# A change to a kernel

A Trainium2 kernel in raw Bass. Each change is traced through the code before it is run; then its result is given, and at the end why.

## The inputs

From the reference program:

~~~python
D_MODEL = 1024
BATCH = 1
SEQ = 512
DEPTH = 1
D_MIX = D_MODEL
ATTN_HEAD_DIM = 64
ATTN_HEADS = (D_MIX // 2) // ATTN_HEAD_DIM
ATTN_KV_HEADS = 2
ATTN_WIDTH = ATTN_HEADS * ATTN_HEAD_DIM
ATTN_KV_WIDTH = ATTN_KV_HEADS * ATTN_HEAD_DIM
WINDOW = 128
BLOCK = 128
ROPE_THETA = 10000.0
GLA_HEADS = 4
GLA_WIDTH = D_MIX - ATTN_WIDTH
GLA_DV = GLA_WIDTH // GLA_HEADS
GLA_DK = GLA_DV // 2
GLA_QK_WIDTH = GLA_HEADS * GLA_DK
GLA_GATE_RANK = 16
GLA_GATE_TAU = 16.0
GLA_CHUNK = 64
D_FF = 2816
PLE_DIM = 256
EPS = 1e-6
IN_SIZES = (ATTN_WIDTH, ATTN_KV_WIDTH, ATTN_KV_WIDTH,
            GLA_QK_WIDTH, GLA_QK_WIDTH, GLA_WIDTH, GLA_GATE_RANK, GLA_WIDTH)
D_IN = sum(IN_SIZES)
DEPTH_2 = 2
MEM_LEN = 256
BLOCK_Q = 128
CONV_W = 3
CONV_CH = D_MODEL // 2
DIFF_HEADS = 4
DIFF_HEAD_DIM = 64
DIFF_V_DIM = 2 * DIFF_HEAD_DIM
DIFF_QK = DIFF_HEADS * 2 * DIFF_HEAD_DIM
DIFF_WIDTH = DIFF_HEADS * DIFF_V_DIM
EVEN_IN = 3 * CONV_CH + 2 * DIFF_QK + DIFF_WIDTH
SB_HEADS = 16
def setup_inputs(seed=0):
    out = dict(first_inputs(seed))
    for name, value in second_inputs(seed + 1).items():
        if name != "x":
            out[name + "_2"] = value
    return out
def setup_inputs(seed=0):
    import zlib
    import numpy as np
    out = dict(_drawn_inputs(seed))
    spreads = {}
    factors = {'q_norm': 8.0,
     'k_norm': 7.386,
     'attn_sinks': 8.0,
     'ple_gate_norm': 4.704,
     'norm_xattn_2': 8.0,
     'norm_mem_2': 8.0,
     'norm_ffn_2': 3.997,
     'even_q_gain_2': 7.149,
     'even_k_gain_2': 7.4,
     'even_subln_2': 6.174,
     'x_q_gain_2': 8.0,
     'x_k_gain_2': 8.0}
    for name, (base, spread) in spreads.items():
        noise = np.random.default_rng([zlib.crc32(name.encode()), seed]).standard_normal(out[name].shape)
        drawn = base * np.exp(spread * noise) if base else spread * noise
        out[name] = __import__('jax').numpy.asarray(drawn.astype(out[name].dtype))
    for name, factor in factors.items():
        out[name] = (out[name] * factor).astype(out[name].dtype)
    return out
~~~

## The kernel

This version passes the check below. Parts that the changes do not touch are left out, as marked.

~~~python
from contextlib import ExitStack
import concourse.bass as bass
import numpy as np
from concourse import mybir
P = 128
SEQ = 512
D = 1024
KT = D // P
DFF = 2816
FT = DFF // P
EPS = 1e-6
NEG = -1e30
TILES = 16
SLAB = TILES * P
NB = SEQ // P
# ... lines 16 to 23 left out
MLP_SLABS = sum(GROUPS) + DOWN * len(GROUPS)
MIX1_SLABS = 10
MIX1_FIRST = 6
# ... lines 27 to 31 left out
AT_MIX1 = AT_MLP1 + MLP_SLABS
# ... lines 33 to 41 left out
SLABS = AT_CONV1 + MLP_SLABS
PIECES = 4
TRI = 10 * P
FAR = 3 * P
# ... lines 46 to 52 stand in the diff
CROSS_ITEMS = [(h, half) for h in range(4) for half in range(2)]
SQUARES_MIX1 = 4 + 1 + 4
SQUARES_EVEN = 4 + 4 + 4
SQUARES_CROSS = KT + KT
# ... lines 57 to 95 left out
    def done(self, sem):
        k = sem.name
        self.n[k] = self.n.get(k, 0) + 1
        self.eng.wait_ge(sem, self.i * self.per.get(k, 0) + self.n[k])
# ... lines 100 to 107 left out
def build(nc, wstream, gains, conv_w, lam_in, base, rope, later, gla_masks, alibi, gate_up,
          x_in, p_in, mem_in, out):
    ctx = ExitStack()
    with ctx:
        def sb(name, shape, dt=FP32, scope=ctx):
            return scope.enter_context(nc.sbuf_tensor(name, shape, dt))
        def sem(name):
            return ctx.enter_context(nc.semaphore(name))
# ... lines 116 to 120 left out
        op_hi = sb("op_hi", [P, KT, SEQ], FP32R)
        op_lo = sb("op_lo", [P, KT, SEQ], FP32R)
# ... lines 123 to 127 left out
        ident, ones, halves = cbase[:, 0, :], cbase[:, 1, :], cbase[:, 2, :]
# ... lines 129 to 134 left out
        sq = sb("sq", [P, 2, SEQ])
# ... lines 136 to 141 left out
        sums = sb("sums", [P, SEQ])
        tmp = sb("tmp", [P, SEQ])
        ident_r = sb("ident_r", [P, P], FP32R)
        neg_sinks = sb("neg_sinks", [P, 8])
        def gcol(name, k=0, n=1):
            return g_sb[:, GAIN[name] + k:GAIN[name] + k + n]
# ... lines 148 to 159 left out
        with ExitStack() as s:
            m1_gq = sb("m1_gq", [P, 2, SEQ], FP32, s)
            m1_gk = sb("m1_gk", [P, 2, SEQ], FP32, s)
            m1_gv = sb("m1_gv", [P, NB, SEQ], FP32, s)
            m1_gog = sb("m1_gog", [P, 4, SEQ], FP32, s)
            m1_b = sb("m1_b", [P, 2, SEQ], FP32, s)
            m1_q = sb("m1_q", [P, 4, SEQ], FP32, s)
            m1_la = sb("m1_la", [P, 2, SEQ], FP32, s)
            gl_end = sb("gl_end", [P, 2, NB], FP32, s)
            with ExitStack() as t:
                m1_gup = sb("m1_gup", [16, 2, P], FP32, t)
                m1_k = sb("m1_k", [P, SEQ], FP32, t)
                m1_band = sb("m1_band", [P, 2 * P], FP32R, t)
                m1_v = sb("m1_v", [P, NB, P], FP32, t)
# ... lines 174 to 179 stand in the diff
                gl_state = sb("gl_state", [P, NB - 1, 2, P], FP32, t)
                gl_a = sb("gl_a", [P, 2, 8, P], FP32, t)
                gl_pad = sb("gl_pad", [P, 2 * P], FP32, t)
                gl_mask = sb("gl_mask", [P, (MASKED - 1) * P // 4], FP32, t)
        with ExitStack() as s:
            pl_g = sb("pl_g", [P, 2, SEQ], FP32, s)
        with ExitStack() as s:
# ... lines 187 to 189 left out
            ev_v = sb("ev_v", [P, NB, SEQ], FP32, s)
# ... lines 191 to 212 left out
        ps = ctx.enter_context(nc.psum_tensor("ps", [P, 8, SEQ], FP32))
# ... lines 214 to 221 left out
        slab_done = sem("slab_done")
        acc_free = sem("acc_free")
# ... lines 224 to 242 left out
        rs_ready = sem("rs_ready")
        rs_used = sem("rs_used")
        v_step = sem("v_step")
# ... lines 246 to 250 left out
        pt_ready = sem("pt_ready")
        pt_copied = sem("pt_copied")
        pv_ready = sem("pv_ready")
        ident_ready = sem("ident_ready")
        band_ready = sem("band_ready")
# ... lines 256 to 261 stand in the diff
        silu_ready = sem("silu_ready")
        gl_e_ready = sem("gl_e_ready")
        gl_x_ready = sem("gl_x_ready")
        gl_kend_ready = sem("gl_kend_ready")
# ... lines 266 to 296 left out
        aux = {k: sem("landed_" + k) for k in
# ... lines 298 to 313 left out
        def acc_rows(c):
            b = pair_of(c)
            return ps[:, b:b + 2, :].rearrange("p b (r n) -> p (b r) n", r=2)
# ... lines 317 to 324 left out
        def gl_decay(l):
            return m1_la if l % 2 else sq
        def gl_turned(t, n):
# ... lines 328 to 333 stand in the diff
            return 2 * (at % 2)
        rs_emb = rs[:, 0, :]
        def emb_bank(o):
            b = pair_of(AT_EMB)
            return ps[:, [b, b + 1, 5, 6, 7][o % 5], :]
        def query_bank(job):
            return 6 + job % 2
# ... lines 341 to 357 left out
        block = ctx.enter_context(nc.Block())
        @block.sync
        def _(sp):
            sp.dma_start(g_sb[:], gains).then_inc(gains_landed, 16)
            for q in range(4):
                sp.dma_start(piece_of_slab(w_raw[:, 0, :], q), piece_of_slab(wstream[0], q)
                             ).then_inc(piece_landed[0][q], 16)
                sp.dma_start(x[:, 2 * q:2 * q + 2, :].rearrange("p k n -> p (k n)"),
                             x_in[:, 2 * q * SEQ:(2 * q + 2) * SEQ]).then_inc(x_landed[q], 16)
            for q in range(PIECES):
                sp.dma_start(piece_of_slab(w_raw[:, 1, :], q), piece_of_slab(wstream[1], q)
                             ).then_inc(piece_landed[1][q], 16)
            sp.dma_start(cbase[:].rearrange("p a b -> p (a b)"), base).then_inc(base_landed, 16)
            pairs = (SLABS - 2) // 2
            with sp.Fori(0, pairs) as i:
                for c in range(2):
                    sp.wait_ge(w_ready, 2 * i + (c + 1))
                    sp.dma_start(w_raw[:, c, :],
                                 wstream[bass.ds(2 * i + (c + 2), 1)].rearrange("a p n -> (a p) n")
                                 ).then_inc(w_landed[c], 16)
            for s in range(2 + 2 * pairs, SLABS):
                sp.wait_ge(w_ready, s - 1)
                sp.dma_start(w_raw[:, s % 2, :], wstream[s]).then_inc(w_landed[s % 2], 16)
            for d in range(DOWN - 1):
                sp.wait_ge(acc_free, SLABS - DOWN + d + 3)
                sp.dma_start(out[:, 2 * d * SEQ:(2 * d + 2) * SEQ],
                             x[:, 2 * d:2 * d + 2, :].rearrange("p k n -> p (k n)")).then_inc(out_written, 16)
            for j in range(2):
                k = KT - 2 + j
                if j:
                    sp.wait_ge(acc_free, SLABS + 2)
                else:
# ... lines 390 to 405 stand in the diff
                    if pieces and k % 2 == 0:
                        if k < KT - 2:
                            pe.wait_ge(piece_ready, (PIECES - 1) * c + k // 2 + 1)
                        else:
# ... lines 410 to 416 stand in the diff
                        mm = mm_(o, w_lo[:, c % 4, w], hi[:, k, 0:cols], start=False, stop=(k == kt - 1))
# ... lines 418 to 435 stand in the diff
                bank = JOB_BANKS[n["job"] % 2] if bank is None else bank
                for k in range(tiles):
                    pe.wait_ge(sq_ready, n["sq"] + 1)
                    mm_(ps[:, bank, 0:cols], mat, sq[:, n["sq"] % 2, 0:cols],
                        start=(k == 0), stop=(k == tiles - 1)).then_inc(sq_summed, 1)
                    n["sq"] += 1
                n["job"] += 1
            def sum_rows(cols=SEQ, columns=True):
                n["xsq"] += KT
                pe.wait_ge(xsq_used, n["xsq"])
                if n["norm"]:
                    pe.wait_ge(rs_x_ready, n["norm"])
                if n["job"]:
                    pe.wait_ge(rs_ready, n["job"])
# ... lines 450 to 456 left out
            def sum_pair():
                pe.wait_ge(rs_ready, n["job"] - 1)
                n["pair"] += 1
                pe.wait_ge(sq_added, n["pair"])
# ... lines 461 to 464 left out
            def by_halves(c, kt, half, hi=h_hi, lo=h_lo, last=False):
                start_slab(c)
                for j in range(2):
# ... lines 468 to 474 left out
                    mm.then_inc(slab_done if j else half, 1)
            def embeddings(c):
                start_slab(c)
                pe.wait_ge(p_cut, 2)
                for o in range(KT):
# ... lines 480 to 486 left out
                    mm.then_inc(emb_done if o < KT - 1 else slab_done, 1)
            def mlp(at, emb=False):
                def up(c, off=0, wait=None, pieces=False):
                    to_features(c, off, wait=wait, pieces=pieces)
                def down(c, size, off, h, emb=False):
                    for d in range(DOWN):
                        if c + d == SLABS - 1:
                            by_halves(c + d, size, half_done)
                        else:
                            to_features(c + d, off, h_hi, h_lo, size, wait=(h_ready, h) if d == 0 else None)
                        if emb and d == 0:
                            sum_rows(columns=False)
                up(at, wait=(op_ready, n["op"]), pieces=(at == 0))
# ... lines 500 to 514 left out
            def project(at, memory=False, first=0):
                for d in range(first, DOWN):
                    to_features(at + d, wait=(op_ready, n["op"]) if d == 0 else None, last=(d == DOWN - 1))
# ... lines 518 to 520 left out
            def quarter_features(c, q, halves_first=False):
# ... lines 522 to 531 left out
                if q == 3:
                    mm.then_inc(slab_done, 1)
            def eighth_features(c, e):
# ... lines 535 to 542 left out
                if e == 7:
                    mm.then_inc(slab_done, 1)
            def eighth_positions(c, e):
                if e == 0:
                    start_slab(c)
                r = e // 2
                wh = w_hi[:, c % 4, :].rearrange("p (k n) -> p k n", k=KT)
                wl = w_lo[:, c % 4, :].rearrange("p (k n) -> p k n", k=KT)
                o = acc_rows(c)[:, r, :]
                for k in range(KT // 2 * (e % 2), KT // 2 * (e % 2 + 1)):
                    xh, xl = op_hi[:, k, r * P:(r + 1) * P], op_lo[:, k, r * P:(r + 1) * P]
                    mm_(o, xh, wh[:, k, :], start=(k == 0), stop=False)
                    mm_(o, xl, wh[:, k, :], start=False, stop=False)
                    mm = mm_(o, xh, wl[:, k, :], start=False, stop=(k == KT - 1))
                if e == 7:
                    mm.then_inc(slab_done, 1)
            def attention(slabs, items, score_parts, p_blocks, outputs, turn_banks, between, scored=None):
                i0, N, T = n["it"], len(items), len(turn_banks)
                pe.wait_ge(rs_used, n["job"])
                for i in range(N + 3):
# ... lines 563 to 574 left out
                    if 2 <= i <= N + 1:
                        pe.wait_ge(p_ready, i0 + i - 1)
                        if i == 2:
                            pe.wait_ge(acc_free, slabs + 2)
                        if i - 2 >= T:
                            pe.wait_ge(pt_copied, i0 + i - 1 - T)
                        for b, src in enumerate(p_blocks(i0 + i - 2, *items[i - 2])):
                            mm = nc.tensor.transpose(ps[:, turn_banks[(i - 2) % T], b * P:(b + 1) * P], src, ident)
                        mm.then_inc(pt_ready, 1)
                    if i >= 3:
                        pe.wait_ge(pt_copied, i0 + i - 2)
# ... lines 586 to 624 stand in the diff
                lo = max(b - 1, 0) * P
                w = (b + 1) * P - lo
# ... lines 627 to 634 stand in the diff
                return [m1_s[:, it % 3, j, a * P:(a + 1) * P] for j in range(2) for a in range(2 if b else 1)]
            def slide_out(it, t, b):
                w = 2 if b else 1
                if b == 0 and t >= 1:
                    pe.wait_ge(slide_copied, t)
                for a in range(w):
                    for j in range(2):
                        mm = mm_(ps[64 * j:64 * j + 64, 3, b * P:(b + 1) * P],
                                 m1_v[:, b - w + 1 + a, 64 * j:64 * j + 64],
# ... lines 644 to 650 stand in the diff
            attention(AT_MIX1 + MIX1_FIRST, SLIDE_ITEMS, slide_scores, slide_blocks, slide_out, [2],
                      slide_between)
            pe.wait_ge(slide_copied, 4)
            pe.wait_ge(e_ready, n["it"])
            def gl_products(l, beside):
                q, k = [(m1_gq, m1_gk), (gl_q, m1_la)][l] if l <= 1 else (gl_q, gl_k)
                if l > 0:
                    pe.wait_ge(gl_qk_ready, l)
                for bp in range(2):
# ... lines 660 to 663 left out
                    elif bp:
                        pe.wait_ge(gl_s_ready, NB - 1)
# ... lines 666 to 697 left out
            pe.wait_ge(acc_free, AT_MIX1 + MIX1_SLABS + 2)
# ... lines 699 to 715 left out
            def half_features(c, upper):
# ... lines 717 to 728 left out
                if upper:
                    mm.then_inc(slab_done, 1)
# ... lines 731 to 743 left out
            to_features(AT_PLE, wait=(op_ready, n["op"]))
# ... lines 745 to 750 left out
            for d in range(4):
                to_features(c + d, wait=(op_ready, n["op"]) if d == 0 else None)
# ... lines 753 to 776 left out
            def out_tile(c, k, first=False, last=False):
# ... lines 778 to 783 left out
                if last:
                    mm.then_inc(slab_done, 1)
            def head_sum(h):
                pe.wait_ge(sq_ready, n["sq"] + 1)
# ... lines 788 to 793 left out
            def diff_scored(i):
                if i in (8, 12):
                    head_sum(i // 4 - 2)
                elif i in (10, 14):
                    pe.wait_ge(rs_ready, n["job"])
# ... lines 799 to 831 left out
            def cross(at, layer):
# ... lines 833 to 835 left out
                def project_keys(h):
                    c = at + KEY_SLABS[h]
                    if h >= 2:
                        pe.wait_ge(rs_ready, n["job"] - (h == 3))
# ... lines 840 to 854 left out
                def project_values(h, rows=(0, 1)):
# ... lines 856 to 862 left out
                    wh = w_hi[:, c % 4, :].rearrange("p (k n) -> p k n", k=KT)
                    wl = w_lo[:, c % 4, :].rearrange("p (k n) -> p k n", k=KT)
                    for r in rows:
                        o = ps[:, values, r * 256:(r + 1) * 256]
                        for k in range(KT):
                            xh, xl = cr_mhi[:, k, r * P:(r + 1) * P], cr_mlo[:, k, r * P:(r + 1) * P]
# ... lines 869 to 979 left out
            def stick_exponent(t, u):
                pe.wait_ge(softplus_cut, 3 * t + u + 1)
                for j in range(2):
                    for kb in UNITS[u]:
                        z = block_at(kb)[1]
                        for b in range(kb, NB):
                            (of, at), w = block_at(b), SEQ - b * P
                            a0 = z + (b - kb) * P
                            _, hi, lo = unit_parts(t, of)
# ... lines 989 to 1028 left out
        def _(act):
            done = Signals(act).done
            n = {"sq": 0, "job": 0, "tile": 0, "it": 0, "h": 0, "conv": 0, "summed": 0, "xsq": 0, "norm": 0,
                 "used": 0}
            f_ = nc.scalar.activation
            def high(c, off=0, half=0):
                if c >= SLABS:
                    return
                act.wait_ge(w_landed[c % 2], 16 * half + 16 * (c // 2))
                if c >= 4:
                    act.wait_ge(slab_done, off + (c - 3))
                elif c == 3:
                    act.wait_ge(slab_done, off + 1)
                f_(w_hi[:, c % 4, :], w_raw[:, c % 2, :], ACT.Copy).then_inc(w_hi_ready, 1)
            def logs_and_exps():
                nc.scalar.preload_act_table_set("natural_log_exp_and_others")
            def load(name, dst, src):
                act.dma_start(dst, src).then_inc(aux[name], 16)
            def square(src):
                if n["sq"] >= 2:
                    act.wait_ge(sq_summed, n["sq"] - 1)
                f_(sq[:, n["sq"] % 2, 0:src.shape[1]], src, ACT.Square).then_inc(sq_ready, 1)
# ... lines 1051 to 1058 left out
            def inverse_rms(size, cols=SEQ, tiles=1, bank=None, src=None):
                n["summed"] += tiles
                act.wait_ge(sq_summed, n["summed"])
                if n["job"] >= 2:
                    act.wait_ge(rs_used, n["job"] - 1)
# ... lines 1064 to 1069 left out
                f_(o, src, ACT.Ln, bias=gcol("eps"), scale=1.0 / size).then_inc(a_step, 1)
                done(a_step)
                f_(o, o, ACT.Exp, scale=-0.5).then_inc(rs_ready, 1)
                n["job"] += 1
            def square_sum(src, to=sq):
                if n["xsq"] >= 2:
                    act.wait_ge(xsq_used, n["xsq"] - 1)
                f_(to[:, n["xsq"] % 2, 0:src.shape[1]], src, ACT.Square).then_inc(xsq_ready, 1)
                n["xsq"] += 1
            def norm_x(name, at, early):
                def high_part(k):
                    f_(op_hi[:, k, :], x[:, k, :], ACT.Copy, scale=gcol(name, k)).then_inc(op_hi_ready, 1)
# ... lines 1082 to 1110 left out
            def inverse_rms_x(row=rs_x, columns=rs_col[:, 0:NB]):
                n["norm"] += 1
                act.wait_ge(sums_summed, n["norm"])
# ... lines 1114 to 1116 left out
                for dst, src in pairs:
                    f_(dst, src, ACT.Ln, bias=gcol("eps"), scale=1.0 / D).then_inc(a_step, 1)
# ... lines 1119 to 1122 left out
            def mlp(at, conv=False, emb=False):
# ... lines 1124 to 1126 left out
                def finish_up(c, f, i):
                    if conv:
                        act.wait_ge(scaled_ready, 8 * i + (n["h"] + f + 1))
                        act.wait_ge(h_ready, 8 * i + (n["h"] + f))
                        for j in range(2):
# ... lines 1132 to 1134 left out
                            f_(conv_buf[:, j, :], u_buf[:, j, :], ACT.Copy, scale=tap).then_inc(tap_ready, 1)
# ... lines 1136 to 1154 left out
                if emb:
                    high(AT_EMB + 3)
                    for o in range(KT):
                        if o < KT - 1:
                            act.wait_ge(emb_done, o + 1)
                        else:
                            act.wait_ge(slab_done, AT_EMB + 1)
                        square_sum(emb_bank(o))
                        if o < KT - 1:
                            f_(pl_e[:, o, :], emb_bank(o), ACT.Copy).then_inc(emb_kept, 1)
# ... lines 1165 to 1174 left out
            def memory_high(layer):
                act.wait_ge(aux[f"mem{layer}"], 16)
# ... lines 1177 to 1217 left out
            for q in range(PIECES):
# ... lines 1219 to 1222 left out
                for k in range(2 * q, 2 * q + 2):
                    f_(op_hi[:, k, :], x[:, k, :], ACT.Copy, scale=gcol("ffn1", k)).then_inc(op_hi_ready, 1)
# ... lines 1225 to 1228 left out
            high(2)
            act.wait_ge(base_landed, 16)
            f_(ident_r[:], ident, ACT.Copy).then_inc(ident_ready, 1)
            mlp(AT_MLP1)
            norm_x("mix", AT_MIX1, True)
            load("m1_c", m1_c[:], rope)
            load("gup", m1_gup[:], gate_up)
            c = AT_MIX1
            high(c + 3)
# ... lines 1238 to 1244 stand in the diff
                inverse_rms(64)
            high(c + 5)
            for t in range(2, 4):
                square_made(m1_q[:, t, :], c + 1)
            for t in range(2):
                inverse_rms(64)
# ... lines 1251 to 1258 stand in the diff
            done(a_step)
# ... lines 1260 to 1265 stand in the diff
            def to_start():
                f_(m1_la[:], m1_b[:], ACT.Exp)
                f_(gl_end[:], m1_b[:].rearrange("p t (b n) -> p t b n", n=P)[:, :, :, P - 1], ACT.Exp
                   ).then_inc(gl_x_ready, 1)
            def to_end(t):
                if t == 0:
                    act.wait_ge(gl_e_ready, 1)
                for b in range(NB):
                    at = slice(b * P, (b + 1) * P)
                    ins = f_(m1_la[:, t, at], m1_b[:, t, at], ACT.Exp, scale=-1.0,
# ... lines 1276 to 1292 left out
            def gl_cornered(l):
                half = 1 << (l - 1)
                for bp in range(2):
# ... lines 1296 to 1298 left out
                    for j in range(0, P, 2 * half):
                        rows = slice(j // 32 * 32, j + half)
# ... lines 1301 to 1308 left out
            act.wait_ge(acc_free, AT_MIX1 + MIX1_SLABS + 2)
# ... lines 1310 to 1337 left out
            def mixer_high(k):
                f_(op_hi[:, k, :], x[:, k, :], ACT.Copy, scale=gcol("mix0", k)).then_inc(op_hi_ready, 1)
# ... lines 1340 to 1364 left out
            act.wait_ge(aux["bias"], 16)
# ... lines 1366 to 1446 left out
            act.wait_ge(aux["taps0"], 16)
# ... lines 1448 to 1450 left out
            for d in range(12):
# ... lines 1452 to 1454 left out
                elif d == 6:
                    act.wait_ge(aux["od_mask"], 16)
                    f_(od_later[:], od_mask[:], ACT.Copy).then_inc(later_ready, 1)
            def soft(t, u):
                buf, _, _ = unit_parts(t, u)
# ... lines 1460 to 1467 left out
            act.wait_ge(slab_done, AT_ODD + ODD_SLABS)
# ... lines 1469 to 1488 left out
        def _(dve):
# ... lines 1490 to 1504 left out
                ins = v.scalar_tensor_tensor(dst, src, gain, rs[:, n["job"] % 2, 0:cols], ALU.mult, ALU.mult)
# ... lines 1506 to 1550 left out
            def rs_rows(rows, n_cols, c0=0):
                return rs_col[:, c0:c0 + rows].unsqueeze(2).to_broadcast([P, rows, n_cols])
            def head_norm(tiles, gains_, cols=SEQ):
                for i, (tile, g) in enumerate(zip(tiles, gains_)):
                    apply(tile, tile, g, cols, last=(i == len(tiles) - 1))
# ... lines 1556 to 1566 left out
            def keep(c, dsts, scale=None):
                dve.wait_ge(slab_done, c + 1)
                for j, dst in enumerate(dsts):
                    rows = dst.shape[0]
                    if scale is None:
                        ins = v.tensor_tensor(dst, acc(c, j)[0:rows, :], rs_x[0:rows, :], ALU.mult)
                    else:
                        ins = v.scalar_tensor_tensor(dst, acc(c, j), scale, rs_x[:], ALU.mult, ALU.mult)
                    if j == len(dsts) - 1:
                        ins.then_inc(acc_free, 1)
                        done(acc_free)
                    else:
                        ins.then_inc(v_step, 1)
                        done(v_step)
            def keep_rows(c, dst, cols=256):
                dve.wait_ge(slab_done, c + 1)
                v.tensor_tensor(dst, acc_rows(c)[:, :, 0:cols], rs_rows(NB, cols), ALU.mult).then_inc(acc_free, 1)
                done(acc_free)
            def low(c, off=0):
                if c >= SLABS:
                    return
                dve.wait_ge(w_hi_ready, off + (c + 1))
                v.tensor_tensor(w_lo[:, c % 4, :], w_raw[:, c % 2, :], w_hi[:, c % 4, :].bitcast(FP32),
                                ALU.subtract).then_inc(w_ready, 1)
            def update_and_norm(c, name, scale=1.0, early=False, first=0, beside=None):
# ... lines 1592 to 1599 left out
                if name is None:
                    for j in range(2):
                        k = KT - 2 + j
                        if j:
                            dve.wait_ge(slab_done, SLABS)
# ... lines 1605 to 1610 left out
            def mlp(at, name, conv=False, scale=0.5, emb=False):
                def up(c, f, i):
                    dve.wait_ge(slab_done, 12 * i + (c + 1))
# ... lines 1614 to 1630 left out
                    else:
                        v.tensor_tensor(sil[:, c % 2, :], acc(c, 0), rs_x[:], ALU.mult).then_inc(scaled_ready, 1)
                        done(scaled_ready)
                        v.tensor_tensor(tmp[:], acc(c, 1), rs_x[:], ALU.mult).then_inc(acc_free, 1)
# ... lines 1635 to 1637 left out
                    v.tensor_tensor(tmp[:], sil[:, c % 2, :], value, ALU.mult).then_inc(v_step, 1)
                    done(v_step)
                    slot = f % 8
                    v.tensor_copy(h_hi[:, slot, :], tmp[:]).then_inc(v_step, 1)
# ... lines 1642 to 1673 left out
                update_and_norm(at + 24 + GROUPS[2] + emb, name, scale, early=True,
                                beside=beside_down if emb else None)
# ... lines 1676 to 1755 left out
            for q in range(PIECES):
                low_piece(1, q)
            mlp(AT_MLP1, "mix")
            c = AT_MIX1
# ... lines 1760 to 1773 stand in the diff
            low(c + 3)
            keep(c + 1, [m1_q[:, 2, :], m1_q[:, 3, :]])
# ... lines 1776 to 1813 stand in the diff
                    dve.wait_ge(pv_ready, it + 1)
                    v.tensor_copy(m1_q[:, t, :], ps[:, 3, :]).then_inc(slide_copied, 1)
                    done(slide_copied)
            b_flat = m1_b[:].rearrange("p a n -> p (a n)")
            e_flat = m1_la[:].rearrange("p a n -> p (a n)")
# ... lines 1819 to 1828 left out
            def running_sums(t):
                for b in range(NB):
                    at = slice(b * P, (b + 1) * P)
                    v.tensor_tensor_scan(m1_b[:, t, at], ones, m1_la[:, t, at], 0.0, ALU.mult, ALU.add
                                         ).then_inc(v_step, 1)
                    done(v_step)
            def from_start():
                dve.wait_ge(gl_x_ready, 1)
                v.tensor_tensor(rs[:], m1_gq[:], m1_la[:], ALU.mult).then_inc(gl_e_ready, 1)
# ... lines 1838 to 1847 left out
            def from_end():
                dve.wait_ge(gl_x_ready, 2)
                v.tensor_tensor(k_to_end(), m1_gk[:], m1_la[:], ALU.mult).then_inc(gl_kend_ready, 1)
# ... lines 1851 to 1857 stand in the diff
                a, b, to = (0, size, m1_la) if l == 1 else (half, half, gl_k)
                dve.wait_ge(gl_x_ready, l + 2)
                if l > 1:
                    dve.wait_ge(gl_p_ready, 2 * l)
                v.tensor_tensor(parts(gl_q)[:, :, a:size], parts(m1_gq)[:, :, a:size],
                                parts(gl_decay(l))[:, :, a:size], ALU.mult).then_inc(v_step, 1)
                done(v_step)
                v.tensor_tensor(parts(to)[:, :, 0:b], parts(m1_gk)[:, :, 0:b], parts(gl_decay(l))[:, :, 0:b],
                                ALU.mult).then_inc(gl_qk_ready, 1)
                done(gl_qk_ready)
            attention(len(SLIDE_ITEMS),
# ... lines 1869 to 1875 stand in the diff
                for bp in range(2):
                    dve.wait_ge(gl_p_ready, 2 * l + bp + 1)
                    if l == 0:
                        ins = v.tensor_tensor(gl_a[:, bp, :, :], gl_raw(bp), spread(ident, 8), ALU.mult)
# ... lines 1880 to 1900 left out
            dve.wait_ge(aux["gl_mask"], 16)
# ... lines 1902 to 1915 left out
            for h in range(4):
                apply(tmp[:], ps[:, h, :], gcol("gla_out"))
                v.tensor_tensor(tmp[:], tmp[:], m1_gog[:, h, :], ALU.mult).then_inc(v_step, 1)
# ... lines 1919 to 1922 left out
            dve.wait_ge(aux["p"], 16)
# ... lines 1924 to 1939 left out
            def gate(k):
# ... lines 1941 to 1943 left out
                else:
                    dve.wait_ge(slab_done, c + 1)
# ... lines 1946 to 1948 left out
            def onto_x_gated(k):
                dve.wait_ge(gated, k + 1)
                v.tensor_tensor(tmp[:], pl_g[:, k % 2, :], pl_e[:, k, :], ALU.mult).then_inc(v_step, 1)
                done(v_step)
                v.tensor_tensor(x[:, k, :], x[:, k, :], tmp[:], ALU.add).then_inc(gated_x, 1)
# ... lines 1954 to 1979 left out
            def convolve(d):
                c = AT_EVEN + EVEN_FIRST
                dve.wait_ge(slab_done, c + d + 1)
# ... lines 1983 to 2000 left out
            def out_gate(d):
                c = AT_EVEN + EVEN_FIRST
                dve.wait_ge(slab_done, c + 4 + d + 1)
# ... lines 2004 to 2024 left out
            dve.wait_ge(aux["lam"], 16)
# ... lines 2026 to 2038 left out
            v.tensor_scalar(stat[:, 35:36], gcol("subln"), 1.0 - LAM0, None, ALU.mult).then_inc(v_step, 1)
# ... lines 2040 to 2058 left out
            def head_operands():
                dve.wait_ge(slab_done, AT_EVEN + EVEN_SLABS)
# ... lines 2061 to 2081 left out
            def cross(at, layer):
                def keep_keys(h):
                    c = at + KEY_SLABS[h]
                    dve.wait_ge(slab_done, c + 1)
# ... lines 2086 to 2088 left out
                def keep_values(h):
                    c = at + VALUE_SLABS[h]
                    dve.wait_ge(slab_done, c + 1)
                    v.tensor_tensor(cr_v[:, :, h * 256:(h + 1) * 256],
                                    ps[:, 2 - keys_bank(at), :].rearrange("p (a n) -> p a n", a=2),
                                    rs_rows(2, 256, NB), ALU.mult).then_inc(acc_free, 1)
                    done(acc_free)
# ... lines 2096 to 2165 left out
            dve.wait_ge(aux["taps0"], 16)
# ... lines 2167 to 2175 left out
            def softplus(t, u):
                buf, hi, lo = unit_parts(t, u)
# ... lines 2178 to 2180 left out
                v.tensor_copy(hi, buf).then_inc(v_step, 1)
                done(v_step)
                v.tensor_tensor(lo, buf, hi.bitcast(FP32), ALU.subtract).then_inc(softplus_cut, 1)
# ... lines 2184 to 2210 left out
            dve.wait_ge(aux["taps1"], 16)
            mlp(AT_CONV1, None, True, 1.0)
def _tiles(w, columns):
    kt = w.shape[0] // P
    out = []
    for c in columns:
        t = np.zeros((w.shape[0], P), w.dtype)
        t[:, :c.shape[1]] = c
        out.append(t.reshape(kt, P, P).transpose(1, 0, 2))
    return out
def _pair(a, b):
    s = np.zeros((P, SLAB), a.dtype)
    flat = np.concatenate([a.reshape(P, -1), b.reshape(P, -1)], axis=1)
    s[:, :flat.shape[1]] = flat
    return s
def _features(w):
    t = _tiles(w, [w[:, i:i + P] for i in range(0, w.shape[1], P)])
    if len(t) % 2:
        t.append(np.zeros_like(t[0]))
    return [_pair(t[i], t[i + 1]) for i in range(0, len(t), 2)]
def _positions(w):
    pad = -w.shape[1] % 256
    if pad:
        w = np.concatenate([w, np.zeros((w.shape[0], pad), w.dtype)], axis=1)
    return [w[:, i:i + 256].reshape(KT, P, 256).transpose(1, 0, 2).reshape(P, SLAB)
            for i in range(0, w.shape[1], 256)]
def _mlp(up_a, up_b, down):
# ... lines 2238 to 2240 left out
    for size in GROUPS:
        out += [_pair(a[f + i], b[f + i]) for i in range(size)]
        rows = down[f * P:(f + size) * P]
        out += _features(rows)
        f += size
    return out
def _by_partition(v):
    return np.asarray(v).reshape(-1, P).T
def _shape_constants():
    f = np.float32
    i, j = np.arange(P)[:, None], np.arange(P)[None, :]
# ... lines 2252 to 2264 stand in the diff
        size, half = 1 << l, 1 << (l - 1)
        gla.append((i // size == j // size) & (i % size < half) & (j % size >= half))
    gla = np.concatenate(gla, axis=1).astype(np.uint8).view(f)
    dist = np.arange(P)[:, None] + (NB - 1) * P - np.arange(SEQ)[None, :]
    slopes = 2.0 ** (-8.0 * np.arange(1, 5) / 4)
    alibi = np.concatenate([np.where(dist >= 0, -8 * s * dist, NEG) for s in slopes], axis=1).astype(f)
    return base, rope, later, gla, alibi
def lay_out(i):
    w_in = i["w_in"][0]
    aq, ak, av, gq, gk, gv, glr, gog = np.split(w_in, np.cumsum([512, 128, 128, 256, 256, 512, 16])[:7], axis=1)
    order = [h for t in range(4) for h in (t, t + 4)]
# ... lines 2276 to 2285 stand in the diff
    slabs += ffn2[:-DOWN] + [np.concatenate([t.reshape(P, 2 * P) for t in pt], axis=1)] + ffn2[-DOWN:]
    slabs += _features(i["ple_w_gate"][0])
    ew = i["even_w_in_2"][0]
    slabs += _features(ew[:, 1536:2560]) + _positions(ew[:, 2560:3072])
    for t in range(4):
        slabs += _features(np.concatenate([ew[:, 512 + t * P:512 + (t + 1) * P],
                                           ew[:, 1024 + t * P:1024 + (t + 1) * P]], axis=1))
    slabs += _features(ew[:, 0:512])
    slabs += _features(i["even_w_out_2"][0])
# ... lines 2295 to 2297 left out
        for where, of in ((KEY_SLABS, _features(kv[:, :D])), (VALUE_SLABS, _positions(kv[:, D:])),
                          (QUERY_SLABS, _features(i["x_w_q_2"][l]))):
# ... lines 2300 to 2312 left out
    cols = {
# ... lines 2314 to 2331 left out
    base, rope, later, gla, alibi = _shape_constants()
    turned = lambda a: np.ascontiguousarray(a.reshape(a.shape[0], -1, P).transpose(2, 1, 0)).reshape(P, -1)
# ... lines 2334 to 2355 left out
~~~

## The check

Each version is built for the chip and then run in the instruction-level simulator with its race detector on. The run must end, and the outputs must be finite and agree with the reference within bounds. A version can fail by a data race, a semaphore race, a deadlock, NaN or inf, wrong values, a read of memory that it has not written, or a refusal by the build. The simulator fills memory that was never written with NaN and refuses most reads of bytes that still belong to an earlier tile. The race detector takes semaphore waits and drains, with what follows from them, as order. Queue order serves between TensorE's matmuls and transposes, except in the row-tile case below; on another engine it does not order a compute instruction's write after an earlier compute instruction's read, whatever the distance. It also counts as data races, when nothing orders them, two engines on one PSUM bank and 32-partition quadrant, reads included; two matmuls from different row tiles of one tiling mode into one bank and quadrant; and two Pool instructions in which different Q7 cores both read or both write the same 16 partitions, the cores being counted from each operand's start partition. A wait on an engine's compute instruction covers its earlier compute instructions. Most reads of SBUF or PSUM bytes last written under another tensor's name are refused, padding included.

## Change 1, to the kernel above

~~~diff
--- before.py
+++ after.py
@@ -46,7 +46,8 @@
 UNITS = [(3, 2), (1,), (0,)]
 UNIT_COLUMNS = [FAR, 3 * P, 4 * P]
 UNIT_AT = [0, FAR, FAR + 3 * P]
-M1C = 2 * SEQ + P + 2 * P
+M1C = 2 * SEQ + 2 * P
+RANK = 16
 LAM0 = 0.8 - 0.6
 SLIDE_ITEMS = [(t, b) for t in range(4) for b in range(NB)]
 DIFF_ITEMS = [(h, b) for h in range(4) for b in range(NB)]
@@ -174,6 +175,7 @@
                 m1_s = sb("m1_s", [P, 3, 2, 2 * P], FP32, t)
                 m1_pt = sb("m1_pt", [P, 2, 4 * P], FP32, t)
                 m1_c = sb("m1_c", [P, M1C], FP32, t)
+                m1_glr = sb("m1_glr", [P, NB, RANK], FP32, t)
             with ExitStack() as t:
                 gl_q = sb("gl_q", [P, 2, SEQ], FP32, t)
                 gl_k = sb("gl_k", [P, 2, SEQ], FP32, t)
@@ -256,6 +258,9 @@
         slide_copied = sem("slide_copied")
         rot_ready = sem("rot_ready")
         rot_read = sem("rot_read")
+        glr_ready = sem("glr_ready")
+        glr_turned = sem("glr_turned")
+        glr_kept = sem("glr_kept")
         gate_ready = sem("gate_ready")
         z_ready = sem("z_ready")
         soft_ready = sem("soft_ready")
@@ -328,6 +333,10 @@
             return gl_k[:, t, n]
         def gl_raw(bp):
             return ps[:, 4 + 2 * bp:6 + 2 * bp, :].rearrange("p c (a n) -> p (c a) n", n=P)
+        def swapped(t):
+            return m1_s[:, t % 3, :, :].rearrange("p a n -> p (a n)")
+        def rotated_tile(t):
+            return m1_q[:, t, :] if t < 4 else m1_k[:]
         def k_to_end():
             return m1_c[:, 0:2 * SEQ].rearrange("p (t n) -> p t n", t=2)
         def keys_bank(at):
@@ -390,16 +399,25 @@
                     sp.wait_ge(half_kept, 1)
                 sp.dma_start(out[:, k * SEQ:(k + 1) * SEQ], x[:, k, :]).then_inc(out_written, 16)
             sp.wait_ge(out_written, 16 * (DOWN + 1))
+        @block.gpsimd
+        def _(pool):
+            for t in range(5):
+                pool.wait_ge(rs_used, t + 1)
+                if t >= 3:
+                    pool.wait_ge(rot_read, t - 2)
+                for a in range(4):
+                    to, of = slice(32 * a, 32 * a + 32), slice(32 * (a ^ 1), 32 * (a ^ 1) + 32)
+                    pool.dma_start(swapped(t)[to, :], rotated_tile(t)[of, :]).then_inc(rot_ready, 16)
         @block.tensor
         def _(pe):
-            n = {"op": 0, "h": 0, "sq": 0, "job": 0, "rot": 0, "it": 0, "xsq": 0, "norm": 0, "pair": 0}
+            n = {"op": 0, "h": 0, "sq": 0, "job": 0, "it": 0, "xsq": 0, "norm": 0, "pair": 0}
             mm_ = nc.tensor.matmul
             def start_slab(c, off=0):
                 pe.wait_ge(w_ready, off + (c + 1))
                 same = pair_of(c) == pair_of(c - 1)
                 pe.wait_ge(acc_free, off + (c + (2 if same else 1)))
             def to_features(c, off=0, hi=op_hi, lo=op_lo, kt=KT, cols=SEQ, wait=None, last=False,
-                            pieces=False):
+                            pieces=False, js=(0, 1)):
                 if not pieces:
                     start_slab(c, off)
                 for k in range(kt):
@@ -410,7 +428,7 @@
                             start_slab(c)
                     if wait is not None:
                         pe.wait_ge(wait[0], wait[1] + (k + 1))
-                    for j in range(2):
+                    for j in js:
                         o, w = acc(c, j)[:, 0:cols], slice((j * kt + k) * P, (j * kt + k + 1) * P)
                         mm_(o, w_hi[:, c % 4, w], hi[:, k, 0:cols], start=(k == 0), stop=False)
                         mm_(o, w_hi[:, c % 4, w], lo[:, k, 0:cols], start=False, stop=False)
@@ -418,18 +436,21 @@
                     if last and k < kt - 1:
                         mm.then_inc(op_used, 1)
                 mm.then_inc(slab_done, 1)
-            def to_positions(c, hi=op_hi, lo=op_lo, rows=SEQ):
+            def to_positions(c, cols=256, beside={}):
                 start_slab(c)
                 wh = w_hi[:, c % 4, :].rearrange("p (k n) -> p k n", k=KT)
                 wl = w_lo[:, c % 4, :].rearrange("p (k n) -> p k n", k=KT)
-                for r in range(rows // P):
-                    o = acc_rows(c)[:, r, :]
+                for r in range(NB):
+                    o = acc_rows(c)[:, r, 0:cols]
                     for k in range(KT):
-                        xh, xl = hi[:, k, r * P:(r + 1) * P], lo[:, k, r * P:(r + 1) * P]
-                        mm_(o, xh, wh[:, k, :], start=(k == 0), stop=False)
-                        mm_(o, xl, wh[:, k, :], start=False, stop=False)
-                        mm = mm_(o, xh, wl[:, k, :], start=False, stop=(k == KT - 1))
-                mm.then_inc(slab_done, 1)
+                        xh, xl = op_hi[:, k, r * P:(r + 1) * P], op_lo[:, k, r * P:(r + 1) * P]
+                        mm_(o, xh, wh[:, k, 0:cols], start=(k == 0), stop=False)
+                        mm_(o, xl, wh[:, k, 0:cols], start=False, stop=False)
+                        mm = mm_(o, xh, wl[:, k, 0:cols], start=False, stop=(k == KT - 1))
+                    if r == NB - 1:
+                        mm.then_inc(slab_done, 1)
+                    if r in beside:
+                        beside[r]()
             def sum_squares(tiles, mat=ones, cols=SEQ, bank=None):
                 if n["job"] >= 2:
                     pe.wait_ge(rs_ready, n["job"] - 1)
@@ -586,39 +607,29 @@
                         outputs(i0 + i - 3, *items[i - 3])
                 n["it"] += N
             mlp(AT_MLP1)
-            def rotate(tile, job):
-                pe.wait_ge(rs_used, job + 1)
-                if n["rot"] >= 2:
-                    pe.wait_ge(rot_read, n["rot"] - 1)
-                mm_(ps[:, 5 + n["rot"] % 2, :], m1_c[:, 2 * SEQ:2 * SEQ + P], tile, start=True, stop=True).then_inc(rot_ready, 1)
-                n["rot"] += 1
             c = AT_MIX1
             to_features(c, wait=(op_ready, n["op"]))
             sum_rows()
             to_features(c + 1)
-            job = n["job"]
             for t in range(2):
                 sum_squares(1, halves)
-            to_features(c + 2)
-            pe.wait_ge(aux["m1_c"], 16)
-            for t in range(2):
-                rotate(m1_q[:, t, :], job + t)
+            to_features(c + 2, js=(0,))
             for t in range(2):
                 sum_squares(1, halves)
-            to_positions(c + 3)
-            for t in range(2, 4):
-                rotate(m1_q[:, t, :], job + t)
+            to_positions(c + 3, P + RANK)
             sum_squares(1, halves)
-            to_features(c + 4)
-            rotate(m1_k[:], job + 4)
-            pe.wait_ge(aux["gup"], 16)
-            pe.wait_ge(acc_free, c + 2 + 3)
-            pe.wait_ge(rot_read, 4)
-            for t in range(2):
-                if t:
-                    pe.wait_ge(rs_ready, n["job"])
-                mm = mm_(ps[:, 6 + t, :], m1_gup[:, t, :], sums[0:16, :], start=True, stop=True)
-            mm.then_inc(gate_ready, 1)
+            def turn_ranks():
+                pe.wait_ge(glr_ready, 1)
+                for b in range(NB):
+                    mm = nc.tensor.transpose(ps[0:RANK, 6, b * P:(b + 1) * P], m1_glr[:, b, :], ident)
+                mm.then_inc(glr_turned, 1)
+            def gates():
+                pe.wait_ge(aux["gup"], 16)
+                pe.wait_ge(glr_kept, 1)
+                for t in range(2):
+                    mm = mm_(ps[:, 5 + t, :], m1_gup[:, t, :], sums[0:RANK, :], start=True, stop=True)
+                mm.then_inc(gate_ready, 1)
+            to_positions(c + 4, beside={0: turn_ranks, 2: gates})
             to_features(c + 5)
             n["op"] += KT
             def slide_scores(i, t, b):
@@ -627,8 +638,8 @@
                 return [(ps[:, 4 + 2 * (i % 2) + j, 0:w], m1_q[64 * j:64 * j + 64, t, b * P:(b + 1) * P],
                          m1_k[64 * j:64 * j + 64, lo:(b + 1) * P], m1_band[:, 2 * P - w:2 * P]) for j in range(2)]
             def slide_between(i):
-                if i < len(SLIDE_ITEMS):
-                    eighth_positions(AT_MIX1 + MIX1_FIRST + i // 8, i % 8)
+                if i // 8 == 1:
+                    eighth_positions(AT_MIX1 + MIX1_FIRST + 1, i % 8)
                 else:
                     eighth_features(AT_MIX1 + MIX1_FIRST + i // 8, i % 8)
             def slide_blocks(it, t, b):
@@ -644,7 +655,6 @@
                                  m1_pt[:, it % 2, (j * w + a) * P:(j * w + a + 1) * P],
                                  start=(a == 0), stop=(a == w - 1))
                 mm.then_inc(pv_ready, 1)
-            pe.wait_ge(rot_read, n["rot"])
             pe.wait_ge(z_ready, 2)
             pe.wait_ge(ident_ready, 1)
             pe.wait_ge(band_ready, 1)
@@ -1238,7 +1248,7 @@
             inverse_rms_x()
             high(c + 4)
             act.wait_ge(aux["m1_c"], 16)
-            f_(m1_band[:], m1_c[:, 2 * SEQ + P:M1C], ACT.Copy).then_inc(band_ready, 1)
+            f_(m1_band[:], m1_c[:, 2 * SEQ:M1C], ACT.Copy).then_inc(band_ready, 1)
             for t in range(2):
                 square_made(m1_q[:, t, :], c)
             for t in range(2):
@@ -1251,8 +1261,9 @@
             high(c + 6)
             square_made(m1_k[:], c + 2)
             inverse_rms(64)
+            act.wait_ge(glr_turned, 1)
+            f_(sums[0:RANK, :], ps[0:RANK, 6, :], ACT.Copy).then_inc(glr_kept, 1)
             high(c + 7)
-            high(c + 8)
             act.wait_ge(z_ready, 2)
             sp = sq[:].rearrange("p a n -> p (a n)")
             f_(sp, m1_la[:].rearrange("p a n -> p (a n)"), ACT.Abs).then_inc(a_step, 1)
@@ -1260,6 +1271,7 @@
             f_(sp, sp, ACT.Exp, scale=-1.0).then_inc(a_step, 1)
             done(a_step)
             f_(sp, sp, ACT.Ln, bias=1.0).then_inc(soft_ready, 1)
+            high(c + 8)
             def slide_exps(it, i):
                 t, b = SLIDE_ITEMS[i]
                 exponentials(it, m1_s, 2 * P if b else P, sinks=2 * t)
@@ -1760,14 +1772,13 @@
             low(c + 2)
             use_rs_x()
             cos, sin = m1_c[:, 0:SEQ], m1_c[:, SEQ:2 * SEQ]
-            def rotated(tile):
-                dve.wait_ge(rot_ready, n["rot"] + 1)
-                v.tensor_tensor(tmp[:], ps[:, 5 + n["rot"] % 2, :], sin, ALU.mult).then_inc(rot_read, 1)
+            def rotated(t):
+                tile = rotated_tile(t)
+                dve.wait_ge(rot_ready, 64 * (t + 1))
+                v.tensor_tensor(tmp[:], swapped(t), sin, ALU.mult).then_inc(rot_read, 1)
                 done(rot_read)
                 v.tensor_tensor(tile, tile, cos, ALU.mult).then_inc(v_step, 1)
                 done(v_step)
-                n["rot"] += 1
-                dve.wait_ge(rot_read, n["rot"])
                 v.tensor_tensor(tile, tile, tmp[:], ALU.add).then_inc(v_step, 1)
                 done(v_step)
             keep(c, [m1_q[:, 0, :], m1_q[:, 1, :]])
@@ -1776,38 +1787,44 @@
             low(c + 4)
             for t in range(2):
                 head_norm([m1_q[:, t, :]], [gcol("q")])
-            keep(c + 2, [m1_k[:], sums[0:16, :]])
+            keep(c + 2, [m1_k[:]])
             low(c + 5)
+            for t in range(2, 4):
+                head_norm([m1_q[:, t, :]], [gcol("q")])
             dve.wait_ge(aux["m1_c"], 16)
             for t in range(2):
-                rotated(m1_q[:, t, :])
-            for t in range(2, 4):
-                head_norm([m1_q[:, t, :]], [gcol("q")])
+                rotated(t)
             dve.wait_ge(slab_done, c + 4)
-            v.tensor_tensor(m1_v[:], acc_rows(c + 3)[:, :, 0:P], rs_rows(NB, P), ALU.mult).then_inc(v_step, 1)
-            done(v_step)
-            v.tensor_tensor(m1_gv[:, :, 0:P], acc_rows(c + 3)[:, :, P:2 * P], rs_rows(NB, P),
+            v.tensor_tensor(m1_glr[:], acc_rows(c + 3)[:, :, P:P + RANK], rs_rows(NB, RANK), ALU.mult
+                            ).then_inc(glr_ready, 1)
+            done(glr_ready)
+            v.tensor_tensor(m1_gv[:, :, 3 * P:4 * P], acc_rows(c + 3)[:, :, 0:P], rs_rows(NB, P),
                             ALU.mult).then_inc(acc_free, 1)
             done(acc_free)
-            for t in range(2, 4):
-                rotated(m1_q[:, t, :])
+            rotated(2)
+            head_norm([m1_k[:]], [gcol("k")])
+            rotated(3)
             low(c + 6)
-            head_norm([m1_k[:]], [gcol("k")])
-            keep(c + 4, [m1_gq[:, 0, :], m1_gq[:, 1, :]], scale=64 ** -0.5)
-            rotated(m1_k[:])
-            low(c + 7)
+            rotated(4)
             dve.wait_ge(gate_ready, 1)
             for t in range(2):
-                v.tensor_scalar(m1_la[:, t, :], ps[:, 6 + t, :], gcol("gate_b", t), None,
+                v.tensor_scalar(m1_la[:, t, :], ps[:, 5 + t, :], gcol("gate_b", t), None,
                                 ALU.add).then_inc(z_ready, 1)
                 done(z_ready)
+            dve.wait_ge(slab_done, c + 5)
+            v.tensor_tensor(m1_v[:], acc_rows(c + 4)[:, :, 0:P], rs_rows(NB, P), ALU.mult).then_inc(v_step, 1)
+            done(v_step)
+            v.tensor_tensor(m1_gv[:, :, 0:P], acc_rows(c + 4)[:, :, P:2 * P], rs_rows(NB, P),
+                            ALU.mult).then_inc(acc_free, 1)
+            done(acc_free)
+            low(c + 7)
             v.tensor_scalar(neg_sinks[:], gcol("sinks", 0, 8), -1.0, None, ALU.mult).then_inc(v_step, 1)
             done(v_step)
             def keep_values(k):
                 if k == 0:
-                    keep_rows(c + 6, m1_gv[:, :, P:3 * P])
+                    keep(c + 6, [m1_gk[:, 0, :], m1_gk[:, 1, :]])
                 else:
-                    keep_rows(c + 7, m1_gv[:, :, 3 * P:4 * P], cols=P)
+                    keep_rows(c + 7, m1_gv[:, :, P:3 * P])
             def slide_out(it, i):
                 t, b = SLIDE_ITEMS[i]
                 if b == NB - 1:
@@ -1851,7 +1868,7 @@
                 done(gl_kend_ready)
             log_decays()
             running_sums(0)
-            keep(c + 5, [m1_gk[:, 0, :], m1_gk[:, 1, :]])
+            running_sums(1)
             def gl_scaled(l):
                 half, size = 1 << (l - 1), 1 << l
                 parts = lambda t: flat(t).rearrange("p (a n) -> p a n", n=size)
@@ -1869,7 +1886,7 @@
                       lambda it, i: maxima(it, 2 * P if SLIDE_ITEMS[i][1] else P, 2 * SLIDE_ITEMS[i][0]),
                       lambda it, i: probabilities(it, m1_s, 2 * P if SLIDE_ITEMS[i][1] else P, sinks=True),
                       slide_out, c, None, {},
-                      {0: lambda: running_sums(1), 4: from_start, 5: lambda: low(c + 8), 7: lambda: keep_values(0),
+                      {0: lambda: keep(c + 5, [m1_gq[:, 0, :], m1_gq[:, 1, :]], scale=64 ** -0.5), 4: from_start, 5: lambda: low(c + 8), 7: lambda: keep_values(0),
                        9: from_end, 10: lambda: gl_decays(1), 12: lambda: low(c + 9), 15: lambda: keep_values(1),
                        16: lambda: low(c + 10), 17: lambda: low(c + 11), 18: lambda: gl_scaled(1)}, outs_first=True)
             def gl_masked(l):
@@ -2252,13 +2269,11 @@
     base = np.concatenate([i == j, np.ones((P, P)), (i // 64) == (j // 64)], axis=1).astype(f)
     inv = (f(10000.0) ** (-np.arange(0, 64, 2, dtype=f) / f(64))).astype(f)
     ang = (np.arange(SEQ, dtype=f)[None, :] * np.tile(inv, 4)[:, None]).astype(f)
-    turn = np.zeros((P, P), f)
-    for m in range(P):
-        turn[m + 32 if m % 64 < 32 else m - 32, m] = -1.0 if m % 64 < 32 else 1.0
+    turned = np.sin(ang) * np.where(i % 64 < 32, -1.0, 1.0)
     q, k = np.arange(P)[:, None], np.arange(2 * P)[None, :]
     rel = k - P - q
     band = np.where((rel <= 0) & (rel > -P), 0.0, NEG)
-    rope = np.concatenate([np.cos(ang), np.sin(ang), turn, band], axis=1).astype(f)
+    rope = np.concatenate([np.cos(ang), turned, band], axis=1).astype(f)
     later = np.concatenate([-1.0 * (i >= j), -np.ones((P, P)), np.where(j > i, 0.0, NEG)], axis=1).astype(f)
     gla = []
     for l in range(1, MASKED):
@@ -2276,10 +2291,10 @@
     aq = aq.reshape(D, 8, 64)[:, order].reshape(D, 512)
     w_out = i["w_out"][0]
     w_out = np.concatenate([w_out[:512].reshape(8, 64, D)[order].reshape(512, D), w_out[512:]])
-    kg = _tiles(w_in, [ak, glr])
     slabs = _mlp(i["ffn1_w_gate"][0], i["ffn1_w_up"][0], i["ffn1_w_down"][0])
-    slabs += _features(aq) + [_pair(kg[0], kg[1])] + _positions(np.concatenate([av, gv[:, :P]], axis=1))
-    slabs += _features(gq) + _features(gk) + _positions(gv[:, P:]) + _features(gog) + _features(w_out)
+    slabs += _features(aq) + _features(ak) + _positions(np.concatenate([gv[:, 3 * P:], glr], axis=1))
+    slabs += _positions(np.concatenate([av, gv[:, :P]], axis=1)) + _features(gq) + _features(gk)
+    slabs += _positions(gv[:, P:3 * P]) + _features(gog) + _features(w_out)
     proj = i["ple_w_proj"][0]
     pt = _tiles(proj, [proj[:, k:k + P] for k in range(0, D, P)])
     ffn2 = _mlp(i["ffn2_w_gate"][0], i["ffn2_w_up"][0], i["ffn2_w_down"][0])
~~~

### Trace

1. Hunks in order.
- Constants: `M1C` loses `P` columns; `RANK = 16`.
- New buffer `m1_glr` [P, 4, 16] in scope `t`; new semaphores `glr_ready`, `glr_turned`, `glr_kept`.
- Helpers `swapped(t)` (view of `m1_s[:, t % 3]`, 512 columns) and `rotated_tile(t)`.
- A new gpsimd block: 5 trips of four DMAs, each adding 16 to `rot_ready`.
- PE: `js` in `to_features`; `cols` and `beside` in `to_positions`; `rotate` removed; rank transpose in bank 6; gates in banks 5 and 6; c+6 now by features and c+7 by positions.
- ACT: band slice moves, `sums[0:16]` copied from bank 6, `high(c + 8)` moves later.
- DVE: `rotated(t)` reads `swapped(t)`; keeps and lows are reordered; `running_sums(1)` moves ahead.
- Host: the sine carries its sign, `turn` is gone, slabs are reordered.

2. Host values. The old product gave out[m] = -x[m+32] for m % 64 < 32, and +x[m-32] otherwise. The DMAs put block a^1 into block a: 0 from 1, 1 from 0, 2 from 3, 3 from 2. The signed sine is -1 on the lower half of each 64. These agree. `rope` is 512 + 512 + 256 columns, equal to `M1C` = 1280, and the band slice begins at 1024. The rotation's arithmetic is consistent.

3. Slabs. The order is q, q, k, [gv 3P: + glr], [av, gv :P], gq, gk, gv P:3P, then gog. `_features(ak)` gives one slab, its second tile zero, and `js=(0,)` with `kt*0+k` uses only the first. Slab c+3 has 144 real columns and `to_positions(c + 3, P + RANK)` covers 144; DVE reads 0:P and P:P+16. Slab c+4 goes to `m1_v` and `m1_gv[:, :, 0:P]`, c+5 to `m1_gq`, c+6 to `m1_gk`, c+7 to `m1_gv[:, :, P:3 * P]`. Every column of `m1_gv` is written once. Ten slabs remain.

4. Gate path. DVE writes `m1_glr` and increments `glr_ready`; PE waits for it in `turn_ranks`, transposing [128, 16] to 16 rows of bank 6 for b = 0..3. ACT waits `glr_turned`, copies to `sums[0:RANK]`, increments `glr_kept`; `gates` waits on that before writing banks 5 and 6. DVE waits `gate_ready` and reads both. Fp32 operands and an fp32 PSUM output are legal here. The old gates used bank 7 after `rs_ready`, so bank 7 appears to be a job bank; the definition of `JOB_BANKS` is left out. The chain itself is complete.

5. Can that chain stall? ACT reaches `glr_turned` after `inverse_rms(64)` for job 4, whose wait on `rs_used` needs 3, supplied by the third q `head_norm`, which DVE issues before any `rotated`. `glr_ready` needs `rotated(0)` and `rotated(1)`, whose DMAs need `rs_used` 1 and 2. `high(c + 7)` follows the copy, while DVE's `low(c + 6)` needs only `high(c + 6)`, issued earlier. DVE waits `gate_ready` before keeping c+4, but the gates sit after r = 2 inside c+4 and do not need that keep. `high(c + 8)` after softplus needs slab c+4 done, and DVE's `low(c + 8)` comes in the attention loop. No cycle appears in the printed lines.

6. Removed waits. `pe.wait_ge(rot_read, n["rot"])` before attention is gone. Score matmuls read `m1_q`, `m1_k` and write banks 4 to 7. `pe.wait_ge(z_ready, 2)` remains, and DVE increments it after `rotated(4)`, so the last tile writes and the reads of banks 5 and 6 precede it. DVE's `done` waits complete each step. That removal is covered.

7. `m1_s` slots. Trips 0, 1, 2 fill slots 0, 1, 2. Trip 3 reuses slot 0 after `rot_read` ≥ 1, trip 4 slot 1 after ≥ 2; `rotated` increments `rot_read` on the instruction that reads `swapped(t)`. Pool reads the tile after `rs_used` ≥ t+1. DVE's in-place write of tile t comes after it waits for `rot_ready`, so the question becomes whether that wait names the right DMAs.

8. `rot_ready` by hand. Trip 0: after `rs_used` ≥ 1, four DMAs, total 64. Trip 1: after `rs_used` ≥ 2, four more. Trip 2: after ≥ 3, four more. Nothing in trips 1 and 2 waits for the DMAs of earlier trips: `if t >= 3:` excludes `rot_read`. Meanwhile DVE runs all four q `head_norm` calls first, so `rs_used` may reach 4 before `rotated(0)`. Up to twelve DMAs, worth 192, can be in flight when DVE meets `dve.wait_ge(rot_ready, 64 * (t + 1))` with 64.

9. Does issue order on the gpsimd queue close this? The Trainium skill's DMA page says that DMAs through one engine or queue are not ordered in completion, that the 16 SDMA engines finish independently, and that two in-flight DMAs sharing a semaphore let a later one's early increments satisfy an earlier one's wait. So 64 may be reached by, say, three of trip 0's DMAs plus 16 from trip 1. The wait can be met by different increments. The `tensor_tensor` then reads `swapped(0)`, or overwrites `m1_q[:, 0, :]`, with a trip-0 DMA still unfinished.

10. Later trips. Trip 3 starts after `rot_read` 1, while trips 1 and 2 may still be pending, so the waits for 128 and 192 are mixed too; trip 4 after `rot_read` 2 likewise mixes with 192 and 256. Only 320 is a full total. Elsewhere the program splits in-flight loads over `piece_landed[..][q]` and `x_landed[q]`, and waits `out_written` only at its total; neither shape orders `rot_ready`.

11. Forecast. Layout, rank path, slots and PSUM hand-overs trace clean where printed. The fault is the shared `rot_ready`, present at the first `rotated(0)`: the semaphore race is the primary defect, and the unordered accesses to `m1_s` and `m1_q` follow from it. A semaphore race is expected to be reported, with a data race the nearest alternative.

Verdict before the run: it fails with a semaphore race (chance of passing: 13 in 100).

### Result

The version failed with a semaphore race.

~~~text
SemaphoreRace: DVE (I-14327) waits for semaphore $154 rot_ready >= 64, which can be met by Pool (I-109) (incremented it to 16), Pool (I-110) (incremented it to 32), Pool (I-111) (incremented it to 48), Pool (I-112) (incremented it to 64) and also by Pool (I-117) (incremented it to 128), Pool (I-119) (incremented it to 144), Pool (I-120) (incremented it to 160), Pool (I-121) (incremented it to 176): on hardware the wait may pass after either.
~~~

## Trying a fix

Steps 8 and 9 found it: Pool's I-109 to I-112 are trip 0, the others later trips, and DVE's wait for 64 on `rot_ready` cannot tell them apart. One semaphore per `m1_s` slot separates them; `rot_read` already orders each slot's reuse after its wait.

~~~diff
--- before.py
+++ after.py
@@ -257,5 +257,5 @@
         band_ready = sem("band_ready")
         slide_copied = sem("slide_copied")
-        rot_ready = sem("rot_ready")
+        rot_ready = [sem(f"rot_ready{a}") for a in range(3)]
         rot_read = sem("rot_read")
         glr_ready = sem("glr_ready")
@@ -408,5 +408,5 @@
                 for a in range(4):
                     to, of = slice(32 * a, 32 * a + 32), slice(32 * (a ^ 1), 32 * (a ^ 1) + 32)
-                    pool.dma_start(swapped(t)[to, :], rotated_tile(t)[of, :]).then_inc(rot_ready, 16)
+                    pool.dma_start(swapped(t)[to, :], rotated_tile(t)[of, :]).then_inc(rot_ready[t % 3], 16)
         @block.tensor
         def _(pe):
@@ -1775,5 +1775,5 @@
             def rotated(t):
                 tile = rotated_tile(t)
-                dve.wait_ge(rot_ready, 64 * (t + 1))
+                dve.wait_ge(rot_ready[t % 3], 64 * (t // 3 + 1))
                 v.tensor_tensor(tmp[:], swapped(t), sin, ALU.mult).then_inc(rot_read, 1)
                 done(rot_read)
~~~

Trips 0, 1 and 2 now count on separate semaphores, each to its full 64. Trips 3 and 4 raise the first two to 128, and are issued only after the `rot_read` step that follows the wait for 64, so their increments are ordered after it. Two more semaphores are needed, likely within the limit. The remaining risk is a second fault in the reordered keeps, the reused banks or left-out lines; the printed hand-overs look complete. Chance of passing: 83 in 100.

The patched version passed the check.

The pass confirms that three semaphores satisfy the race checks. The patched version was not run on a chip. This is a cure: all four DMAs of a trip are needed for its threshold, and trips 0 to 2 may still overlap, so no part of the change is given up. The three edits were run only together. The forecast left the semaphore limit at "likely"; the build accepted the two more.

## Why change 1 failed

The message reports that the wait for 64 can be met by the increments of trip 0 and also by those of later trips. The Trainium skill's DMA page gives the rule behind it: DMAs of one queue are not ordered in completion, so where DMAs in flight share a semaphore, a later one's early increments can satisfy the wait for an earlier one.

Before the change, PE matmuls raised `rot_ready` by 1 each. They complete in program order, so a count named its tile.

A chip could be harmed: DVE could read a partly filled `swapped(0)`, or overwrite `m1_q[:, 0, :]` while a DMA still reads it.

The trace in hindsight. The forecast of the verdict was right, and steps 8 and 9 decided it. One point of step 10 is false: trip 4 also waits for `rs_used` ≥ 5, which `head_norm([m1_k[:]], [gcol("k")])` supplies, and DVE issues that after `rotated(2)`. Trip 4 therefore cannot be in flight at the wait for 192 and mixes only with 256. Step 4 rested on left-out lines for bank 7 and said so; step 5 covered only printed lines. The patched version keeps the rank chain, the dropped `rot_read` wait and the slot reuse unchanged, so its pass settles the doubts of steps 4 and 5 for the check. The unordered accesses to `m1_s` and `m1_q` named in step 11 follow from the same wait and are gone in the patched version.

To carry over. When a change puts several groups of DMAs on one semaphore, check whether a later group's increments are ordered after the wait for an earlier group, or after the increments which that wait counts. If they are ordered after neither, a threshold below the full total of what may have been issued does not identify the earlier group, even on one queue.
